# A change to a kernel

A Trainium2 kernel in Tile for eight cores. Each change is traced through the code before it is run; then its result is given, and at the end why.

## The inputs

From the reference program:

~~~python
D_MODEL = 2048
BATCH = 1
SEQ = 1024
DEPTH = 1
CTX_LEN = 256
GRID_W = 64
MIX_WIDTH = D_MODEL
POOL_WIDTH = MIX_WIDTH // 2
SSM_WIDTH = MIX_WIDTH - POOL_WIDTH
POOL_WINDOWS = (2, 4, 8, 16)
POOL_GROUPS = len(POOL_WINDOWS)
POOL_GROUP_W = POOL_WIDTH // POOL_GROUPS
SSM_GROUP_CH = 16
SSM_GROUPS = SSM_WIDTH // SSM_GROUP_CH
SSM_STATE = 64
DT_MIN = 1e-3
DT_MAX = 1e-1
EPS = 1e-6
kernel_name = "hybrid_pool_s5_prefix_dit_block"
_drawn_inputs = setup_float32
def setup_float32(seed: int = 0) -> dict:
    key = jax.random.key(0)
    k = jax.random.split(key, 24)
    nrm = jax.random.normal
    D, G, N, H = D_MODEL, SSM_GROUPS, SSM_STATE, SSM_GROUP_CH
    n_idx = jnp.arange(N, dtype=jnp.float32)
    return {
        "x": nrm(k[0], (BATCH, SEQ, D), jnp.float32),
        "c": nrm(k[1], (BATCH, D), jnp.float32),
        "ctx": nrm(k[2], (BATCH, CTX_LEN, D), jnp.float32),
        "c_ctx": nrm(k[3], (D,), jnp.float32),
        "ada_w": nrm(k[4], (DEPTH, D, 3 * D), jnp.float32) * (0.5 * D ** -0.5),
        "ada_b": 0.01 * nrm(k[5], (DEPTH, 3 * D), jnp.float32),
        "norm_g": 1.0 + 0.01 * nrm(k[6], (DEPTH, D), jnp.float32),
        "in_w": nrm(k[7], (DEPTH, D, 2 * MIX_WIDTH), jnp.float32) * D ** -0.5,
        "pool_w": nrm(k[8], (DEPTH, POOL_GROUPS, POOL_GROUP_W, POOL_GROUP_W), jnp.float32) * POOL_GROUP_W ** -0.5,
        "pool_scale": 1.0 + 0.1 * nrm(k[9], (DEPTH, POOL_WIDTH), jnp.float32),
        "s5_lam_re": -0.5 + 0.01 * nrm(k[10], (DEPTH, 2, G, N), jnp.float32),
        "s5_lam_im": jnp.pi * n_idx + 0.01 * nrm(k[11], (DEPTH, 2, G, N), jnp.float32),
        "s5_log_dt": jax.random.uniform(k[12], (DEPTH, 2, G), jnp.float32,
                                        minval=math.log(DT_MIN), maxval=math.log(DT_MAX)),
        "s5_b_re": nrm(k[13], (DEPTH, 2, G, N, H), jnp.float32) * (2 * H) ** -0.5,
        "s5_b_im": nrm(k[14], (DEPTH, 2, G, N, H), jnp.float32) * (2 * H) ** -0.5,
        "s5_c_re": nrm(k[15], (DEPTH, 2, G, H, N), jnp.float32) * N ** -0.5,
        "s5_c_im": nrm(k[16], (DEPTH, 2, G, H, N), jnp.float32) * N ** -0.5,
        "s5_d": nrm(k[17], (DEPTH, SSM_WIDTH), jnp.float32),
        "glu_w": nrm(k[18], (DEPTH, SSM_WIDTH, 2 * SSM_WIDTH), jnp.float32) * SSM_WIDTH ** -0.5,
        "glu_b": 0.01 * nrm(k[19], (DEPTH, 2 * SSM_WIDTH), jnp.float32),
        "out_w": nrm(k[20], (DEPTH, MIX_WIDTH, D), jnp.float32) * MIX_WIDTH ** -0.5,
        "final_g": 1.0 + 0.01 * nrm(k[21], (D,), jnp.float32),
    }
def setup_float32(seed=0):
    import zlib
    import numpy as np
    out = dict(_drawn_inputs(seed))
    spreads = {}
    factors = {'ctx': 64.0,
     'c_ctx': 64.0,
     'ada_b': 8.0,
     'norm_g': 31.402,
     'pool_scale': 4.068,
     's5_lam_re': 64.0,
     's5_lam_im': 54.392,
     's5_log_dt': 64.0,
     's5_b_re': 64.0,
     's5_b_im': 64.0,
     's5_c_re': 64.0,
     's5_c_im': 64.0,
     'glu_b': 64.0,
     'final_g': 29.898}
    for name, (base, spread) in spreads.items():
        noise = np.random.default_rng([zlib.crc32(name.encode()), seed]).standard_normal(out[name].shape)
        drawn = base * np.exp(spread * noise) if base else spread * noise
        out[name] = __import__('jax').numpy.asarray(drawn.astype(out[name].dtype))
    for name, factor in factors.items():
        out[name] = (out[name] * factor).astype(out[name].dtype)
    return out
def setup_inputs():
    return {k: jnp.asarray(v).astype(jnp.bfloat16) for k, v in setup_float32(0).items()}
~~~

## The kernel

This version passes the check below. Parts that the changes do not touch are left out, as marked.

~~~python
import math
import ml_dtypes
import numpy as np
import concourse.bass as bass
import concourse.tile as tile
from concourse import mybir
from concourse.replica_groups import get_dma_mask_from_physical, logical_to_physical_core_id, CoreAddress
BF = mybir.dt.bfloat16
F32 = mybir.dt.float32
ACT = mybir.ActivationFunctionType
OP = mybir.AluOpType
GROUPS = [list(range(8))]
EPS = 1e-6
MAGIC = 12582912.0
TWO_PI = 6.2831845
def input_shard_spec():
    A = ("core_a", "core_b", "hbm")
    return {
        "x": (None, A, None),
        "ctx": (None, A, None),
# ... lines 21 to 54 left out
            return np.clip(t + h, 0, n) - np.clip(t - h, 0, n)
        cc = (cnt(16)[:, None] * cnt(64)[None, :]).reshape(128, 8)
        small[core, :, 0:8] = -cc
        small[core, :, 8:24] = 1.0 / cnt(16)
        small[core, :, 24:88] = 1.0 / cnt(64)
    return strip.reshape(8, 128, 1136), small
SHARE = {
    "adaS": "A0", "adaG": "A0", "bpa0": "A0", "adaH": "A1", "bpa1": "A1",
    "w_ps": "W0", "bsaP0": "W0", "w_zz": "W1", "bsaP1": "W1",
# ... lines 64 to 70 stand in the diff
ENG = mybir.EngineType
def kernel(tc, ins, outs):
    with tc.manual_schedule(engines={ENG.PE, ENG.Pool, ENG.SP, ENG.DVE, ENG.Activation}):
        _body(tc, ins, outs)
def _body(tc, ins, outs):
    nc = tc.nc
    V, S, G, PE, SY = nc.vector, nc.scalar, nc.gpsimd, nc.tensor, nc.sync
    half = np.arange(128) < 64
    k8 = np.arange(8)
# ... lines 80 to 83 left out
    iota_d = nc.inline_tensor(np.tile(np.arange(160), (128, 1)).astype(np.float32), "iota_c")
# ... lines 85 to 88 left out
    with tc.sbuf_pool(name="sb", bufs=1) as sb, tc.psum_pool(name="ps", bufs=8) as pp:
        def T(shape, dt, name, tag=None):
            return sb.tile(shape, dt, name=name, tag=tag or SHARE.get(name, name))
        def edge(inst, dep, kind):
            tc.add_manual_dep(inst.ins, dep.ins.name, mybir.DependencyInfo(kind, mybir.DependencyReason.DATA), reason="issue order")
            return inst
        def after(inst, dep):
            return edge(inst, dep, mybir.DependencyClass.Sync)
        def bank(name, dt=F32):
            return pp.tile([128, 512 if dt == F32 else 1024], dt, name=name, tag="bank")
        xr = T([128, 2048], BF, "xr")
        cr = T([32, 2048], BF, "cr")
        cv = T([128, 2, 2], BF, "cv")
        etab = T([128, 18], F32, "etab")
        iota = T([128, 160], F32, "iota")
        ident = T([128, 128], BF, "ident")
# ... lines 105 to 109 left out
        w_ps = T([128, 16, 2, 128], BF, "w_ps")
# ... lines 111 to 117 left out
        one = T([128, 1], F32, "one")
        hpi = T([128, 1], F32, "hpi")
        warm = T([128, 1], F32, "warm")
        Qxt = T([128, 2, 8, 15, 16], BF, "Qx")
        Qx = [Qxt[:, 0], Qxt[:, 1]]
        xaf = [T([128, 4128], BF, f"xa{j}") for j in range(4)]
        xa = [t[:, 0:4096].rearrange("p (r f) -> p r f", r=8) for t in xaf]
        aw = ins["ada_w"][0].rearrange("(k p) c -> p k c", p=128)
        iw = ins["in_w"][0].rearrange("(k p) c -> p k c", p=128)
        S.dma_start(out=cv[:, :, 0], in_=ins["c"][0].rearrange("(k p) -> p k", p=128))
        S.dma_start(out=cv[:, :, 1], in_=ins["c_ctx"][:].rearrange("(k p) -> p k", p=128))
        SY.dma_start(out=xr[:], in_=ins["x"][0])
        G.memset(one[:], 1.0)
        G.memset(rowsA[:], 0.0)
        SY.dma_start(out=ident[:], in_=ident_d[:])
        SY.dma_start(out=rowsA[0:8, :].rearrange("g (d n) -> g d n", d=2), in_=ins["s5_lam_re"][0].rearrange("d g n -> g d n"))
        SY.dma_start(out=rowsA[8:16, :].rearrange("g (d n) -> g d n", d=2), in_=ins["s5_lam_im"][0].rearrange("d g n -> g d n"))
        SY.dma_start(out=ldt[:], in_=ins["s5_log_dt"][0].rearrange("d g -> g d"))
        SY.dma_start(out=adaS[:], in_=aw[:, :, 2048:4096])
        SY.dma_start(out=etab[:], in_=table_d[:])
        SY.dma_start(out=adaH[:], in_=aw[:, :, 0:2048])
        SY.dma_start(out=rowsB[0:16, :], in_=ins["norm_g"][0].rearrange("(j p) -> j p", p=128))
        SY.dma_start(out=rowsB[16:48, :], in_=ins["ada_b"][0, 0:4096].rearrange("(j p) -> j p", p=128))
        pid = SY.partition_id()
        G.memset(ones[:], 1.0)
        for t in xaf:
            G.memset(t[:, 4096:4128], 0.0)
        S.activation(out=warm[:], in_=one[:], func=ACT.Sqrt)
        V.memset(hpi[:], math.pi / 2)
# ... lines 147 to 151 left out
        def inv_rms(ss, n, name):
            rin = T([128, 1], F32, name + "_rin")
            V.tensor_scalar(out=rin[0:n, :], in0=ss[0:n, :], scalar1=1.0 / 2048, scalar2=EPS, op0=OP.mult, op1=OP.add)
# ... lines 155 to 157 left out
        V.tensor_copy(out=rowsA[32:40, :].rearrange("g (d n) -> g d n", d=2), in_=ldt[:].unsqueeze(2).broadcast_to([8, 2, 64]))
        b = bank("colp", BF)
        PE.transpose(b[:, 0:40], rowsA[:], ident[0:40, 0:40])
        cols = T([128, 40], F32, "cols")
        V.tensor_copy(out=cols[:], in_=b[:, 0:40])
# ... lines 163 to 167 left out
        S.activation(out=th[:], in_=cvf, func=ACT.Tanh, scale=0.5)
        lre, lim, ldc = cols[:, 0:8], cols[:, 8:16], cols[:, 32:40]
        dt = T([128, 8], F32, "dt")
        S.activation(out=dt[:], in_=ldc, func=ACT.Exp)
        for h in range(4):
            V.tensor_scalar(out=xn[:, 512 * h:512 * h + 512], in0=xr[:, 512 * h:512 * h + 512], scalar1=rin[:], scalar2=None, op0=OP.mult)
        xt = [T([128, 16, 4, 8], BF, f"xt{j}") for j in range(4)]
        ct = T([128, 16, 32], BF, "ct")
        ca = T([128, 8, 16, 32], BF, "ca")
        xtp = []
        for j in range(4):
            b = bank(f"xtp{j}", BF)
            for q in range(4):
                PE.transpose(b[:, 128 * q:128 * q + 128], xn[:, 128 * (4 * j + q):128 * (4 * j + q) + 128], ident[:])
            xtp.append(b)
        def xt_copy(e, j):
            return e(out=xt[j][:].rearrange("p c k e -> p k c e"), in_=xtp[j][:, 0:512].rearrange("p (k c e) -> p k c e", k=4, c=16))
        xt_copy(S.copy, 0)
        V.tensor_scalar(out=th[:], in0=th[:], scalar1=1.0, scalar2=0.5, op0=OP.add, op1=OP.mult)
        sc = T([128, 2, 2], BF, "sc")
        V.tensor_tensor(out=sc[:].rearrange("p a b -> p (a b)"), in0=th[:], in1=cvf, op=OP.mult)
        ar = T([128, 8], F32, "ar")
        rho = T([128, 8], F32, "rho")
        V.tensor_tensor(out=ar[:], in0=lre, in1=dt[:], op=OP.mult)
        V.tensor_tensor(out=rho[:], in0=lim, in1=dt[:], op=OP.mult)
        ang = T([128, 8, 18], F32, "ang")
        mag = T([128, 8, 18], F32, "mag")
        tmpa = T([128, 8, 18], F32, "tmpa")
        tmp8 = T([128, 8], F32, "tmp8")
        eb = etab[:].unsqueeze(1).broadcast_to([128, 8, 18])
        V.tensor_tensor(out=mag[:], in0=ar[:].unsqueeze(2).broadcast_to([128, 8, 18]), in1=eb, op=OP.mult)
        V.tensor_scalar(out=rho[:], in0=rho[:], scalar1=1.0 / (2.0 * math.pi), scalar2=None, op0=OP.mult)
        def frac(eng, out, in_, tmp):
            eng.tensor_scalar(out=tmp, in0=in_, scalar1=MAGIC, scalar2=MAGIC, op0=OP.add, op1=OP.subtract)
            eng.tensor_tensor(out=out, in0=in_, in1=tmp, op=OP.subtract)
        S.activation(out=mag[:], in_=mag[:], func=ACT.Exp)
        frac(V, rho[:], rho[:], tmp8[:])
        V.tensor_tensor(out=ang[:], in0=rho[:].unsqueeze(2).broadcast_to([128, 8, 18]), in1=eb, op=OP.mult)
        frac(V, ang[:], ang[:], tmpa[:])
        absa = T([128, 8, 18], F32, "absa")
        V.scalar_tensor_tensor(out=absa[:], in0=ang[:], scalar=0.25, in1=ang[:], op0=OP.is_gt, op1=OP.subtract)
        shp = T([128, 64], F32, "shp")
        def ada(src, i):
            b = bank(f"ada{i}")
            first = None
            for j in range(16):
                for k in range(2):
# ... lines 215 to 247 stand in the diff
        den = T([128, 8], F32, "den")
        t0 = T([128, 8], F32, "t0")
        t1 = T([128, 8], F32, "t1")
        t2 = T([128, 8], F32, "t2")
        fr = T([128, 8], F32, "fr")
        fi = T([128, 8], F32, "fi")
        V.tensor_tensor(out=den[:], in0=lre, in1=lre, op=OP.mult)
        V.tensor_tensor(out=t0[:], in0=lim, in1=lim, op=OP.mult)
        V.tensor_tensor(out=den[:], in0=den[:], in1=t0[:], op=OP.add)
        V.reciprocal(out=den[:], in_=den[:])
        V.tensor_scalar(out=t0[:], in0=Are[:, :, 16], scalar1=-1.0, scalar2=None, op0=OP.add)
        V.tensor_tensor(out=t1[:], in0=t0[:], in1=lre, op=OP.mult)
        V.tensor_tensor(out=t2[:], in0=Aim[:, :, 16], in1=lim, op=OP.mult)
        V.tensor_tensor(out=t1[:], in0=t1[:], in1=t2[:], op=OP.add)
        V.tensor_tensor(out=fr[:], in0=t1[:], in1=den[:], op=OP.mult)
        V.tensor_tensor(out=t1[:], in0=Aim[:, :, 16], in1=lre, op=OP.mult)
        V.tensor_tensor(out=t2[:], in0=t0[:], in1=lim, op=OP.mult)
        V.tensor_tensor(out=t1[:], in0=t1[:], in1=t2[:], op=OP.subtract)
        V.tensor_tensor(out=fi[:], in0=t1[:], in1=den[:], op=OP.mult)
        s3 = [128, 8, 16]
        bbr = T(s3, F32, "bbr")
        bbi = T(s3, F32, "bbi")
        u0 = T(s3, F32, "u0")
        b = bank("colb", BF)
        PE.transpose(b[:, 0:48], rowsB[:], ident[0:48, 0:48])
        colb = T([128, 48], F32, "colb")
        V.tensor_copy(out=colb[:], in_=b[:, 0:48])
        Cr = T([128, 8, 16], BF, "Cr")
        Ci = T([128, 8, 16], BF, "Ci")
        nCi = T([128, 8, 16], BF, "nCi")
        mod = T([128, 2, 16, 2], F32, "mod")
        rt = T([128, 8, 160], F32, "rt")
        rtu = T([128, 8, 160], F32, "rtu")
        CT = T([128, 8, 160], BF, "CT")
        ST = T([128, 8, 160], BF, "ST")
        DD = T([128, 8, 8, 16], BF, "DD")
        R8 = T([128, 8, 160], F32, "R8")
        s4 = [128, 8, 8, 16]
        eQr, eQi, ePr, ePi = Are[:, :, 0:8], Aim[:, :, 0:8], Are[:, :, 8:16], Aim[:, :, 8:16]
        m0 = T(s4, F32, "m0")
        m1 = T(s4, F32, "m1")
        m0p = T(s4, F32, "m0p")
        m1p = T(s4, F32, "m1p")
        Qc = [T(s4, BF, "Qcr"), T(s4, BF, "Qci")]
        Pm = [T(s4, BF, "Pr"), T(s4, BF, "Pni")]
        def outer(e, ta, tb, out, A0, B0, A1, B1, op):
            def ex(a):
                return a.unsqueeze(3).broadcast_to(s4)
            def bx(x):
                return x.unsqueeze(2).broadcast_to(s4)
            e.tensor_tensor(out=ta, in0=ex(A0), in1=bx(B0), op=OP.mult)
            e.tensor_tensor(out=tb, in0=ex(A1), in1=bx(B1), op=OP.mult)
            yield None
            yield e.tensor_tensor(out=out, in0=ta, in1=tb, op=op)
        def xchg(outs_, ins_, sem, pattern, gather):
            cc_.remote_dma_broadcast_einops(outs_, ins_, remote_sem=sem, **{"repeat" if gather else "rearrange": pattern})
            cc_.wait_inc(sem, 16, acquire=[outs_])
        def xkv(k):
            return xa[k // 4].rearrange("p r (c k e) -> p k (r c) e", k=4, e=8)[:, k % 4]
        def modulate(j):
# ... lines 308 to 315 stand in the diff
        def spread(i):
            S.copy(out=Qx[i][0:64, :, 0:8], in_=Qc[i][0:64])
            S.copy(out=Qx[i][64:128, :, 7:15], in_=Qc[i][64:128])
        with tc.collective(replica_groups=GROUPS, shared_outs=[sg[:], ca[:]] + xa, sems=6) as cc_:
            def xgather(j):
                xchg(xa[j], xt[j][:].rearrange("p c k e -> p (c k e)"), cc_.sems[2 + j], "R p f -> S p R f", True)
# ... lines 322 to 337 stand in the diff
            V.tensor_tensor(out=u0[:], in0=Bi[:], in1=fib, op=OP.mult)
            V.tensor_tensor(out=bbr[:], in0=bbr[:], in1=u0[:], op=OP.subtract)
            V.tensor_tensor(out=bbi[:], in0=Bi[:], in1=frb, op=OP.mult)
# ... lines 341 to 346 stand in the diff
                PE.transpose(b[:, 128 * i:128 * i + 128], crow[:, i], ident[:])
            V.tensor_copy(out=Cr[:].rearrange("p a b -> p (a b)"), in_=b[:, 0:128])
# ... lines 349 to 383 stand in the diff
            for g4 in range(4):
                for i in range(2):
# ... lines 386 to 419 stand in the diff
            for k in range(8):
                o = (g % 4) * 128 + k * 16
                for i in range(2):
                    lw = Qx[i][:, g].rearrange("p e c -> p (e c)")[:, (7 - k) * 16:(7 - k) * 16 + 128]
                    PE.matmul(tts[g // 4][:, o:o + 16], lw, (Cr, nCi)[i][:, g], start=i == 0, stop=i == 1)
        def toeplitz_add(gh):
            t = TT[:, 4 * gh:4 * gh + 4].rearrange("p a b -> p (a b)")
# ... lines 427 to 438 stand in the diff
        gw = T([128, 8, 2, 128], BF, "gw")
        rows2 = T([32, 128], BF, "rows2")
        fgb = T([128, 256], BF, "fgb")
        pw = T([128, 4, 2, 256], BF, "pw")
        ow = T([128, 16, 256], BF, "ow")
        for z in range(2):
            d = SY.dma_start(out=w_z[z], in_=iw[:, :, bass.ds(pid * 128 + 2048 + 1024 * z, 128)])
            if z == 0:
                after(d, qlast)
        SY.dma_start(out=smallc[:], in_=small_d[bass.ds(pid, 1)].squeeze(0))
        SY.dma_start(out=strip[:].rearrange("p a b -> p (a b)"), in_=strip_d[bass.ds(pid, 1)].squeeze(0))
        SY.dma_start(out=rows2[0:16, :], in_=ins["ada_b"][0, 4096:6144].rearrange("(j p) -> j p", p=128))
        SY.dma_start(out=rows2[16:24, :], in_=ins["pool_scale"][0].rearrange("(j p) -> j p", p=128))
        for y in range(2):
            SY.dma_start(out=rows2[24 + 4 * y:28 + 4 * y, :], in_=ins["glu_b"][0, 1024 * y:1024 * y + 1024].rearrange("(j p) -> j p", p=128)[bass.ds(pid, 1), :].broadcast_to([4, 128]))
        SY.dma_start(out=adaG[:], in_=aw[:, :, 4096:6144])
        for y in range(2):
            SY.dma_start(out=gw[:, :, y], in_=ins["glu_w"][0].rearrange("(k p) c -> p k c", p=128)[:, :, bass.ds(pid * 128 + 1024 * y, 128)])
        SY.dma_start(out=pw[:], in_=ins["pool_w"][0].rearrange("q (i p) c -> p q i c", p=128))
        SY.dma_start(out=ow[:], in_=ins["out_w"][0].rearrange("(k p) c -> p k c", p=128))
        SY.dma_start(out=fgb[:], in_=ins["final_g"][bass.ds(pid * 256, 256)].partition_broadcast(128))
        invc = T([128, 16, 64], F32, "invc")
        G.tensor_tensor(out=invc[:], in0=smallc[:, 8:24].unsqueeze(2).broadcast_to([128, 16, 64]), in1=smallc[:, 24:88].unsqueeze(1).broadcast_to([128, 16, 64]), op=OP.mult)
        Vt = T([128, 2, 8, 160], BF, "Vt")
        R8v = R8[:].rearrange("p a b -> p (a b)")
        def summaries(gh):
            for g in range(4 * gh, 4 * gh + 4):
                b = bank(f"vps{g}")
                for i in range(2):
                    o = 160 * i
                    PE.matmul(b[0:64, o:o + 160], QT[:, g, i, 0:64], U[:, g, :], start=True, stop=True)
                    PE.matmul(b[64:128, o:o + 32], QT[:, g, i, 64:128], U[:, g, 31::-1], start=True, stop=True)
                    PE.matmul(b[64:128, o + 32:o + 160], QT[:, g, i, 64:128], U[:, g, 159:31:-1], start=True, stop=True)
                (V.tensor_copy if g in (1, 3) else S.copy)(out=Vt[:, :, g, :], in_=b[:, 0:320].rearrange("p (i c) -> p i c", i=2))
# ... lines 473 to 476 left out
        def scan(gh):
            q = slice(4 * gh, 4 * gh + 4)
            ctb = CT[:, q].unsqueeze(1).broadcast_to([128, 2, 4, 160])
            V.tensor_tensor(out=w1[:, :, q], in0=Vt[:, :, q], in1=ctb, op=OP.mult)
            V.tensor_tensor(out=w2[:, 0, q], in0=Vt[:, 1, q], in1=ST[:, q], op=OP.mult)
            V.tensor_tensor(out=w2[:, 1, q], in0=Vt[:, 0, q], in1=ST[:, q], op=OP.mult)
            V.tensor_tensor(out=w1[:, 0, q], in0=w1[:, 0, q], in1=w2[:, 0, q], op=OP.add)
            V.tensor_tensor(out=w1[:, 1, q], in0=w1[:, 1, q], in1=w2[:, 1, q], op=OP.subtract)
            for i in range(2):
                V.tensor_tensor_scan(out=gs[:, i, q].rearrange("p a b -> p (a b)"), data0=R8v[:, 640 * gh:640 * gh + 640],
                                     data1=w1[:, i, q].rearrange("p a b -> p (a b)"), initial=0.0, op0=OP.mult, op1=OP.add)
            V.tensor_tensor(out=w1[:, :, q], in0=gs[:, :, q], in1=ctb, op=OP.mult)
            V.tensor_tensor(out=w2[:, 0, q], in0=gs[:, 1, q], in1=ST[:, q], op=OP.mult)
            V.tensor_tensor(out=w2[:, 1, q], in0=gs[:, 0, q], in1=ST[:, q], op=OP.mult)
            for i, op in ((0, OP.subtract), (1, OP.add)):
                V.tensor_tensor(out=hs[0:64, i, q], in0=w1[0:64, i, q, 31:159], in1=w2[0:64, i, q, 31:159], op=op)
                V.tensor_tensor(out=hs[64:128, i, q], in0=w1[64:128, i, q, 158:30:-1], in1=w2[64:128, i, q, 158:30:-1], op=op)
        y_sb = T([128, 8, 8, 16], BF, "y_sb")
        def readout(gh):
            b = bank(f"yps{gh}")
            n = 0
            for g4 in range(4):
                g = 4 * gh + g4
                o = b[:, 128 * g4:128 * g4 + 128]
                for lw, rw in ((U[:, g, 32:160], TT[:, g]), (hs[:, 0, g], Pm[0][:, g].rearrange("p k c -> p (k c)")), (hs[:, 1, g], Pm[1][:, g].rearrange("p k c -> p (k c)"))):
                    PE.matmul(o, lw, rw, start=n == 0, stop=n == 11)
                    n += 1
            S.activation(out=y_sb[:, :, 4 * gh:4 * gh + 4, :].rearrange("p k g h -> p g k h"),
                         in_=b[:].rearrange("p (g k h) -> p g k h", g=4, k=8), func=ACT.Gelu_apprx_tanh)
        zs = [T([128, 1024], BF, f"zs{z}") for z in range(2)]
        def z_part(z):
            acc = [bank(f"zp{z}{h}") for h in range(2)]
            for k in range(16):
                for h in range(2):
                    PE.matmul(acc[h][:], w_z[z][:, k], xkv(k)[:, 64 * h:64 * h + 64], start=k == 0, stop=k == 15)
            return acc
        def z_silu(z, acc):
            zt = T([128, 2, 512], F32, f"zt{z}")
            for h in range(2):
                S.activation(out=zt[:, h], in_=acc[h][:], func=ACT.Tanh, scale=0.5)
                V.scalar_tensor_tensor(out=zs[z][:, 512 * h:512 * h + 512], in0=zt[:, h], scalar=1.0, in1=acc[h][:], op0=OP.add, op1=OP.mult)
        summaries(0)
        summaries(1)
        upc = T([128, 2, 8, 128], BF, "upc")
        up, ucnt = upc[:, 0], upc[:, 1]
        for q in range(4):
            src = ups[q][:].rearrange("p (k w c) -> p w k c", k=2, w=2)[:, 0]
            S.copy(out=up[:, 2 * q:2 * q + 2], in_=src)
            for i in range(2):
                S.mul(out=ucnt[:, 2 * q + i], in_=src[:, i], mul=smallc[:, 2 * q + i:2 * q + i + 1])
# ... lines 527 to 533 stand in the diff
        win = [bank(f"win{h}") for h in range(2)]
        for h in range(2):
            for e in range(8):
                PE.matmul(win[h][:], up[:, e], strip[:, 8 * h:8 * h + 8, 7 - e:71 - e], start=e == 0, stop=False)
            for e in range(8):
                PE.matmul(win[h][:].rearrange("p (j e) -> p e j", e=8)[:, e], ucnt[:, e], ident[:, 64 * h:64 * h + 64], start=False, stop=e == 7)
        wn = T([128, 1024], BF, "wn")
        mT = T([128, 1024], BF, "mT")
        for h in range(2):
            S.copy(out=wn[:, 512 * h:512 * h + 512], in_=win[h][:])
            G.tensor_tensor(out=mT[:, 512 * h:512 * h + 512], in0=wn[:, 512 * h:512 * h + 512], in1=invc[:, 8 * h:8 * h + 8].rearrange("p a b -> p (a b)"), op=OP.mult)
        b = bank("ada2")
        for j in range(16):
            for k in range(2):
                PE.matmul(b[:, j:j + 1], adaG[:, k, 128 * j:128 * j + 128], sc[:, k, 0:1], start=k == 0, stop=k == 1)
        gp = T([128, 16], F32, "gp")
        S.copy(out=gp[:], in_=b[:, 0:16])
        b = bank("colp2", BF)
        PE.transpose(b[:, 0:32], rows2[:], ident[0:32, 0:32])
        cols2 = T([128, 32], F32, "cols2")
        S.copy(out=cols2[:], in_=b[:, 0:32])
        hb = T([128, 1], F32, "hb")
        S.mul(out=hb[:], in_=cols2[:, 28:29], mul=0.5)
        S.activation(out=warm[:], in_=one[:], func=ACT.Gelu_apprx_tanh)
        gg = T([128, 8, 16], F32, "gg")
# ... lines 559 to 597 stand in the diff
        vpid = nc.s_assert_within(V.partition_id(), min_val=0, max_val=7)
        gdg = T([128, 2, 128], BF, "gdg")
        for i in range(2):
            V.tensor_scalar(out=gdg[:, i], in0=ident[:], scalar1=gcl[:, bass.ds(2 * vpid + i, 1)], scalar2=None, op0=OP.mult)
        zp = z_part(1)
        z_silu(1, zp)
        del zp
        b = bank("gbc")
        PE.matmul(b[:, 0:256], ones[:], gdg[:].rearrange("p a b -> p (a b)"), start=True, stop=True)
        gbc = T([128, 2, 256], BF, "gbc_sb")
        V.tensor_scalar(out=gbc[:, 0], in0=b[:, 0:256], scalar1=0.5, scalar2=None, op0=OP.mult)
# ... lines 609 to 633 stand in the diff
        sst = T([128, 8], F32, "sst")
        eps = T([128, 1], F32, "eps")
        V.memset(eps[:], EPS)
        def out_block(r):
            b = bank(f"ops{r}")
            for k in range(16):
                lw = bpa[k // 4][:, r, k % 4] if k < 8 else bsa[r // 2][:, k - 8, 128 * (r % 2):128 * (r % 2) + 128]
                PE.matmul(b[:, 0:256], lw, ow[:, k], start=k == 0, stop=k == 15)
            vr = v[:, r % 4]
            V.tensor_tensor(out=vr, in0=b[:, 0:256], in1=xres[:, r], op=OP.add)
            S.activation(out=vj[:], in_=vr, func=ACT.Square, accum_out=sst[:, r:r + 1])
            S.copy(out=fin[:, r, 256:257], in_=sst[:, r:r + 1])
            V.tensor_tensor(out=fin[:, r, 0:256], in0=vr, in1=fgb[:], op=OP.mult)
        def send(r):
            G.tensor_tensor(out=fin[:, r, 257:258], in0=sst[:, r:r + 1], in1=fin[:, r, 256:257], op=OP.subtract)
            rv = recv[r // 2][:, r % 2]
            for arm in tc.SwitchCoreId([mybir.EngineType.Pool], n=128):
                pnc, rid, mask = _route(arm, 0)
                cc_.remote_dma(rv[:, arm.logical % 8], fin[:, r], remote_sem=cc_.sems[r], pid=pnc, routing_id=rid, dma_engine_mask=mask)
                if arm.logical % 8 == 0:
                    cc_.wait_inc(cc_.sems[r], sum(_engines(arm, c) for c in range(8)), acquire=[rv])
        rs = T([128, 8], F32, "rs")
        def finish(r):
            rv = recv[r // 2][:, r % 2]
            o = rs[:, r:r + 1]
            V.tensor_reduce(out=o, in_=rv[:, :, 256:258], axis=mybir.AxisListType.XY, op=OP.add)
            V.tensor_scalar(out=o, in0=o, scalar1=0.0, scalar2=None, op0=OP.max)
            S.activation(out=o, in_=o, func=ACT.Sqrt, scale=1.0 / 2048, bias=eps[:])
        def scale(r):
            rv = recv[r // 2][:, r % 2]
# ... lines 664 to 675 stand in the diff
            scale(r)
~~~

## The check

Each version is built for the chip and then run in the instruction-level simulator with its race detector on. The run must end, and the outputs must be finite and agree with the reference within bounds. A version can fail by a data race, a semaphore race, a deadlock, NaN or inf, wrong values, a read of memory that it has not written, or a refusal by the build. The simulator fills memory that was never written with NaN and refuses most reads of bytes that still belong to an earlier tile. Tile gives a tile its slot at its first write; tiles of one tag take their slots in the order in which the code first writes them, while other ready work may be reordered; a deadlock over slots is found when the kernel is built.

## Change 1, to the kernel above

~~~diff
--- before.py
+++ after.py
@@ -64,7 +64,7 @@
     "xa0": "X0", "xa1": "X1", "xa2": "X2", "xa3": "X3",
     "ca": "CA", "ow": "CA", "cn": "CN", "gw": "CN",
     "rt": "R0", "w1": "R0", "v": "R0", "rtu": "R1", "w2": "R1", "m0": "M0", "Vt": "M0", "m1": "M1", "hs": "M1",
-    "Qx": "QX", "Qcr": "QC0", "y_sb": "YS", "wn": "YS", "zt0": "XN", "zt1": "XN", "mA": "QC0", "Qci": "QC1", "zA": "QC1", "DD": "DD", "bp": "DD",
+    "Qx": "QX", "Qcr": "QC0", "y_sb": "YS", "wn": "YS", "zt0": "XN", "zt1": "XN", "mA": "QC0", "Qci": "QC1", "zA": "QC1", "DD": "DD", "bp": "DD", "hct": "J",
     "u_sb": "US", "zs0": "US", "ucT": "UC", "zs1": "UC", "QT": "QT", "xres": "QT", "xr": "XR", "fin": "XR",
     "yT0": "xt0", "yT1": "xt1", "sgm": "xt2", "yg": "xt3", "junk": "J", "m0p": "J", "invc": "J", "cr": "CR", "m1p": "XN", "pw": "CR", "xn": "XN", "upc": "XN",
 }
@@ -215,33 +215,30 @@
                     m = PE.matmul(b[:, 2 * j:2 * j + 2], src[:, k, 128 * j:128 * j + 128], sc[:, k], start=k == 0, stop=k == 1)
                     first = first or m
             return b, first
+        iw4 = ins["in_w"][0].rearrange("(k p) (w c) -> p k w c", p=128, c=1024)
         def load_ps(j, dep):
             ks = slice(4 * j, 4 * j + 4)
-            for w in range(2):
-                d = SY.dma_start(out=w_ps[:, ks, w], in_=iw[:, ks, bass.ds(pid * 128 + 1024 * w, 128)])
-                if w == 0 and dep is not None:
-                    after(d, dep)
+            d = SY.dma_start(out=w_ps[:, ks], in_=iw4[:, ks, 0:2, bass.ds(pid * 128, 128)])
+            if dep is not None:
+                after(d, dep)
         bS, _ = ada(adaS, 0)
         bH, mH = ada(adaH, 1)
         load_ps(0, mH)
+        SY.dma_start(out=iota[:], in_=iota_d[:])
         for d in range(2):
             SY.dma_start(out=Br[64 * d:64 * d + 64], in_=ins["s5_b_re"][0, d].rearrange("g n c -> n g c"))
             SY.dma_start(out=Bi[64 * d:64 * d + 64], in_=ins["s5_b_im"][0, d].rearrange("g n c -> n g c"))
         for i, nm in enumerate(("s5_c_re", "s5_c_im")):
             SY.dma_start(out=crow[:, i].rearrange("p (d n) -> p d n", d=2), in_=ins[nm][0].rearrange("d g h n -> (g h) d n"))
         SY.dma_start(out=drow[:], in_=ins["s5_d"][0].partition_broadcast(128))
+        SY.dma_start(out=cr[:], in_=ins["ctx"][0])
         load_ps(1, None)
-        SY.dma_start(out=cr[:], in_=ins["ctx"][0])
-        SY.dma_start(out=iota[:], in_=iota_d[:])
         V.tensor_copy(out=shp[:, 0:32], in_=bS[:, 0:32])
-        for j in range(1, 4):
-            xt_copy(V.tensor_copy, j)
         sg = T([128, 8, 64], F32, "sg")
         Are = T([128, 8, 18], F32, "Are")
         Aim = T([128, 8, 18], F32, "Aim")
         S.activation(out=Aim[:], in_=ang[:], func=ACT.Sin, scale=TWO_PI)
         S.activation(out=Are[:], in_=absa[:], func=ACT.Sin, scale=-TWO_PI, bias=hpi[:])
-        S.activation(out=warm[:], in_=one[:], func=ACT.Sqrt)
         S.copy(out=shp[:, 32:64], in_=bH[:, 0:32])
         V.tensor_tensor(out=Are[:], in0=Are[:], in1=mag[:], op=OP.mult)
         V.tensor_tensor(out=Aim[:], in0=Aim[:], in1=mag[:], op=OP.mult)
@@ -308,8 +305,8 @@
             for k in range(4 * j, 4 * j + 4):
                 V.tensor_scalar(out=xkv(k), in0=xkv(k), scalar1=mod[:, 0, k, 0:1], scalar2=mod[:, 1, k, 0:1], op0=OP.mult, op1=OP.add)
         ups = [bank(f"ups{h}") for h in range(4)]
-        def proj(j):
-            for k in range(4 * j, 4 * j + 4):
+        def proj(j, n=4, s=0):
+            for k in range(4 * j + s, 4 * j + n):
                 xv = xkv(k)
                 for e in range(8):
                     PE.matmul(ups[e // 2][:, 256 * (e % 2):256 * (e % 2) + 256], xv[:, :, e], w_ps[:, k].rearrange("p a b -> p (a b)"), start=k == 0 and e % 2 == 0, stop=k == 15 and e % 2 == 1)
@@ -322,16 +319,20 @@
             xgather(0)
             xchg(sg[:], shp[:], cc_.sems[0], "R p f -> S p R f", True)
             G.memset(Qxt[:].rearrange("p a b c d -> p (a b c d)").bitcast(F32), 0.0)
-            xgather(1)
-            xgather(2)
             gcol, adab = colb[:, 0:16], colb[:, 16:48]
             V.tensor_reduce(out=mod[:].rearrange("p i a b -> p (i a b)"), in_=sg[:].rearrange("p r f -> p f r"), axis=mybir.AxisListType.X, op=OP.add)
             V.tensor_tensor(out=mod[:, 0], in0=mod[:, 0], in1=adab[:, 16:32].unsqueeze(2).broadcast_to([128, 16, 2]), op=OP.add)
             V.tensor_tensor(out=mod[:, 1], in0=mod[:, 1], in1=adab[:, 0:16].unsqueeze(2).broadcast_to([128, 16, 2]), op=OP.add)
-            modc = V.scalar_tensor_tensor(out=mod[:, 0], in0=mod[:, 0], scalar=1.0, in1=gcol.unsqueeze(2).broadcast_to([128, 16, 2]), op0=OP.add, op1=OP.mult)
+            V.scalar_tensor_tensor(out=mod[:, 0], in0=mod[:, 0], scalar=1.0, in1=gcol.unsqueeze(2).broadcast_to([128, 16, 2]), op0=OP.add, op1=OP.mult)
+            for j in range(1, 4):
+                for k in range(4):
+                    m = S.activation(out=xt[j][:, :, k], in_=xtp[j][:, 128 * k:128 * k + 128].rearrange("p (c e) -> p c e", e=8), func=ACT.Identity,
+                                     scale=mod[:, 0, 4 * j + k, 0:1], bias=mod[:, 1, 4 * j + k, 0:1])
+                    if k == 0 and j > 1:
+                        load_ps(j, m)
+                xgather(j)
+            G.tensor_tensor(out=rt[:], in0=ang[:, :, 17:18].broadcast_to([128, 8, 160]), in1=iota[:].unsqueeze(1).broadcast_to([128, 8, 160]), op=OP.mult)
             modulate(0)
-            load_ps(2, modc)
-            load_ps(3, None)
             proj(0)
             frb, fib = fr[:].unsqueeze(2).broadcast_to(s3), fi[:].unsqueeze(2).broadcast_to(s3)
             V.tensor_tensor(out=bbr[:], in0=Br[:], in1=frb, op=OP.mult)
@@ -341,6 +342,10 @@
             V.tensor_tensor(out=u0[:], in0=Br[:], in1=fib, op=OP.mult)
             V.tensor_tensor(out=bbi[:], in0=bbi[:], in1=u0[:], op=OP.add)
             c_ss = square_sum(cr[:], 32, "rc")
+            frac(V, rt[:], rt[:], rtu[:])
+            V.scalar_tensor_tensor(out=rtu[:], in0=rt[:], scalar=0.25, in1=rt[:], op0=OP.is_gt, op1=OP.subtract)
+            S.activation(out=ST[:], in_=rt[:], func=ACT.Sin, scale=TWO_PI)
+            S.activation(out=CT[:], in_=rtu[:], func=ACT.Sin, scale=-TWO_PI, bias=hpi[:])
             cin = inv_rms(c_ss, 32, "rc")
             b = bank("crowp", BF)
             for i in range(2):
@@ -349,35 +354,32 @@
             V.tensor_copy(out=Ci[:].rearrange("p a b -> p (a b)"), in_=b[:, 128:256])
             V.tensor_scalar(out=nCi[:], in0=Ci[:], scalar1=-1.0, scalar2=None, op0=OP.mult)
             V.tensor_scalar(out=cn[:], in0=cr[:], scalar1=cin[0:32, :], scalar2=None, op0=OP.mult)
+            S.copy(out=R8[:], in_=mag[:, :, 17:18].broadcast_to([128, 8, 160]))
+            qi = outer(G, m0p[:], m1p[:], Qc[1][:], eQr, bbi[:], eQi, bbr[:], OP.add)
+            next(qi)
+            qlast = next(qi)
+            for _ in outer(V, m0[:], m1[:], Qc[0][:], eQr, bbr[:], eQi, bbi[:], OP.subtract):
+                pass
+            proj(1)
+            proj(2, 2)
             b = bank("ctp", BF)
             for q in range(16):
                 PE.transpose(b[:, 32 * q:32 * q + 32], cn[:, 128 * q:128 * q + 128], ident[0:32, 0:32])
-            S.copy(out=ct[:].rearrange("p a b -> p (a b)"), in_=b[:, 0:512])
-            S.copy(out=R8[:], in_=mag[:, :, 17:18].broadcast_to([128, 8, 160]))
-            qi = outer(G, m0p[:], m1p[:], Qc[1][:], eQr, bbi[:], eQi, bbr[:], OP.add)
-            next(qi)
-            xgather(3)
-            qlast = next(qi)
+            cs = [128, 16, 32]
+            hct = T(cs, F32, "hct")
+            V.tensor_tensor(out=hct[:], in0=b[:, 0:512].rearrange("p (a b) -> p a b", a=16), in1=mod[:, 0, :, 1:2].broadcast_to(cs), op=OP.mult)
+            V.tensor_tensor(out=ct[:], in0=hct[:], in1=mod[:, 1, :, 1:2].broadcast_to(cs), op=OP.add)
             xchg(ca[:], ct[:], cc_.sems[1], "R p k t -> S p R k t", True)
         G.memset(R8[:, :, 0:1], 0.0)
-        G.tensor_tensor(out=rt[:], in0=ang[:, :, 17:18].broadcast_to([128, 8, 160]), in1=iota[:].unsqueeze(1).broadcast_to([128, 8, 160]), op=OP.mult)
-        for Z in (outer(V, m0[:], m1[:], Qc[0][:], eQr, bbr[:], eQi, bbi[:], OP.subtract),
-                  outer(G, m0p[:], m1p[:], Pm[0][:], ePr, Cr[:], ePi, Ci[:], OP.subtract),
+        for Z in (outer(G, m0p[:], m1p[:], Pm[0][:], ePr, Cr[:], ePi, Ci[:], OP.subtract),
                   outer(G, m0p[:], m1p[:], Pm[1][:], ePr, nCi[:], ePi, Cr[:], OP.subtract)):
             for _ in Z:
                 pass
         G.tensor_tensor(out=DD[:], in0=ident[:].rearrange("p (k h) -> p k h", k=8).unsqueeze(1).broadcast_to([128, 8, 8, 16]),
                         in1=drow[:].rearrange("p (g h) -> p g h", g=8).unsqueeze(2).broadcast_to([128, 8, 8, 16]), op=OP.mult)
+        spread(1)
         spread(0)
-        spread(1)
-        modulate(1)
-        proj(1)
-        frac(V, rt[:], rt[:], rtu[:])
-        modulate(2)
-        proj(2)
-        V.scalar_tensor_tensor(out=rtu[:], in0=rt[:], scalar=0.25, in1=rt[:], op0=OP.is_gt, op1=OP.subtract)
-        S.activation(out=ST[:], in_=rt[:], func=ACT.Sin, scale=TWO_PI)
-        S.activation(out=CT[:], in_=rtu[:], func=ACT.Sin, scale=-TWO_PI, bias=hpi[:])
+        proj(2, 4, 2)
         QT = T([128, 8, 2, 128], BF, "QT")
         for gh in range(2):
             b = bank(f"qtp{gh}", BF)
@@ -386,34 +388,29 @@
                     o = (g4 * 2 + i) * 128
                     PE.transpose(b[:, o:o + 128], Qc[i][:, 4 * gh + g4].rearrange("p k c -> p (k c)"), ident[:])
             (S.copy if gh else V.tensor_copy)(out=QT[:, 4 * gh:4 * gh + 4].rearrange("p a b c -> p (a b c)"), in_=b[:])
-        modulate(3)
         hc = ca
-        for k in range(16):
-            if k % 8 < 3:
-                S.activation(out=hc[:, :, k], in_=ca[:, :, k], func=ACT.Identity, scale=mod[:, 0, k, 1:2], bias=mod[:, 1, k, 1:2])
-            else:
-                V.tensor_scalar(out=hc[:, :, k], in0=ca[:, :, k], scalar1=mod[:, 0, k, 1:2], scalar2=mod[:, 1, k, 1:2], op0=OP.mult, op1=OP.add)
-        proj(3)
-        u_sb = T([128, 8, 8, 16], BF, "u_sb")
-        for q in range(4):
-            (V.tensor_copy if q % 2 else S.copy)(out=u_sb[:, :, 2 * q:2 * q + 2, :].rearrange("p g k c -> p k g c"),
-                                                in_=ups[q][:].rearrange("p (k w g c) -> p w k g c", k=2, w=2, g=8)[:, 1])
+        proj(3, 2)
         ucp = bank("ucp")
         for k in range(16):
             PE.matmul(ucp[:, 0:256], w_ps[:, k, 1], hc[:, :, k], start=k == 0, stop=k == 15)
         uc = T([128, 8, 32], BF, "uc")
         S.copy(out=uc[:].rearrange("p e (r c) -> p r c e", r=8), in_=ucp[:, 0:256].rearrange("p (r c e) -> p r c e", r=8, e=8))
+        proj(3, 4, 2)
+        b = bank("uctp", BF)
+        for e in range(8):
+            PE.transpose(b[0:32, 128 * e:128 * e + 128], uc[:, e], ident[:])
+        ucT = T([32, 8, 8, 16], BF, "ucT")
+        u_sb = T([128, 8, 8, 16], BF, "u_sb")
+        for q in range(4):
+            (V.tensor_copy if q % 2 else S.copy)(out=u_sb[:, :, 2 * q:2 * q + 2, :].rearrange("p g k c -> p k g c"),
+                                                in_=ups[q][:].rearrange("p (k w g c) -> p w k g c", k=2, w=2, g=8)[:, 1])
+        V.tensor_copy(out=ucT[:].rearrange("p g k c -> p k g c"), in_=b[0:32, :].rearrange("p (k g c) -> p k g c", k=8, g=8))
         U = T([128, 8, 160], BF, "U")
         b = bank("utp", BF)
         for g in range(8):
             PE.transpose(b[:, 128 * g:128 * g + 128], u_sb[:, g].rearrange("p k c -> p (k c)"), ident[:])
         V.tensor_copy(out=U[:, 0:4, 32:160], in_=b[:, 0:512].rearrange("p (g c) -> p g c", g=4))
         S.copy(out=U[:, 4:8, 32:160], in_=b[:, 512:1024].rearrange("p (g c) -> p g c", g=4))
-        b = bank("uctp", BF)
-        for e in range(8):
-            PE.transpose(b[0:32, 128 * e:128 * e + 128], uc[:, e], ident[:])
-        ucT = T([32, 8, 8, 16], BF, "ucT")
-        V.tensor_copy(out=ucT[:].rearrange("p g k c -> p k g c"), in_=b[0:32, :].rearrange("p (k g c) -> p k g c", k=8, g=8))
         TT = T([128, 8, 128], BF, "TT")
         tts = [bank("ttp0")]
         def toeplitz(g):
@@ -427,12 +424,10 @@
             S.copy(out=t, in_=tts[gh][:])
             G.tensor_tensor(out=t, in0=t, in1=DD[:, 4 * gh:4 * gh + 4].rearrange("p a b c -> p (a b c)"), op=OP.add)
         toeplitz(0)
-        toeplitz(1)
         b = bank("uctp2", BF)
         for g in range(8):
             PE.transpose(b[:, 32 * g:32 * g + 32], ucT[:, g].rearrange("p k c -> p (k c)"), ident[0:32, 0:32])
         S.copy(out=U[:, :, 0:32], in_=b[:, 0:256].rearrange("p (g c) -> p g c", g=8))
-        toeplitz(2)
         adaG = T([128, 2, 2048], BF, "adaG")
         smallc = T([128, 88], F32, "smallc")
         strip = T([128, 16, 71], BF, "strip")
@@ -527,7 +522,7 @@
         scan(0)
         scan(1)
         tts.append(bank("ttp1"))
-        for g in range(3, 8):
+        for g in range(1, 8):
             toeplitz(g)
         for gh in range(2):
             toeplitz_add(gh)
@@ -559,39 +554,37 @@
         xres = T([128, 8, 256], BF, "xres")
         mA = T([128, 8, 128], BF, "mA")
         zA = T([128, 8, 128], BF, "zA")
-        zp = z_part(0)
-        z_silu(0, zp)
-        del zp
-        with tc.collective(replica_groups=GROUPS, shared_outs=[zA[:], xres[:], gg[:], mA[:]], sems=4) as cc_:
+        ya = [T([128, 8, 512], BF, f"ya{h}") for h in range(2)]
+        bpa = [T([128, 8, 4, 128], BF, f"bpa{h}") for h in range(2)]
+        with tc.collective(replica_groups=GROUPS, shared_outs=[zA[:], xres[:], gg[:], mA[:]] + [t[:] for t in ya + bpa], sems=8) as cc_:
             xchg(xres[:], xr[:].rearrange("p (s f) -> p s f", s=8), cc_.sems[1], "R p S f -> S p R f", False)
             xchg(mA[:], mT[:].rearrange("p (s t) -> p s t", s=8), cc_.sems[3], "R p S t -> S p R t", False)
             xchg(gg[:], gp[:], cc_.sems[2], "R p f -> S p R f", True)
+            zp = z_part(0)
+            z_silu(0, zp)
+            del zp
             xchg(zA[:], zs[0][:].rearrange("p (s t) -> p s t", s=8), cc_.sems[0], "R p S t -> S p R t", False)
-        readout(0)
-        readout(1)
-        yT = [T([128, 512], BF, f"yT{h}") for h in range(2)]
-        b = bank("ytp", BF)
-        for e in range(8):
-            PE.transpose(b[:, 128 * e:128 * e + 128], y_sb[:, e].rearrange("p g h -> p (g h)"), ident[:])
-        for h in range(2):
-            (V.tensor_copy if h else S.copy)(out=yT[h][:].rearrange("p (c e) -> p e c", e=8), in_=b[:].rearrange("p (e c) -> p e c", e=8)[:, :, 64 * h:64 * h + 64])
-        ya = [T([128, 8, 512], BF, f"ya{h}") for h in range(2)]
-        with tc.collective(replica_groups=GROUPS, shared_outs=[t[:] for t in ya], sems=2) as cc_:
+            readout(0)
+            readout(1)
+            yT = [T([128, 512], BF, f"yT{h}") for h in range(2)]
+            b = bank("ytp", BF)
+            for e in range(8):
+                PE.transpose(b[:, 128 * e:128 * e + 128], y_sb[:, e].rearrange("p g h -> p (g h)"), ident[:])
             for h in range(2):
-                xchg(ya[h][:], yT[h][:], cc_.sems[h], "R p f -> S p R f", True)
-        bp = T([128, 8, 128], BF, "bp")
-        pbk = [bank(f"pbk{h}") for h in range(2)]
-        for j in range(8):
-            q, o = j // 2, j % 2
-            for i in range(2):
-                PE.matmul(pbk[j // 4][:, 128 * (j % 4):128 * (j % 4) + 128], pw[:, q, i, 128 * o:128 * o + 128], mA[:, 2 * q + i], start=i == 0, stop=i == 1)
-        psc = cols2[:, 16:24]
-        for j in range(8):
-            V.scalar_tensor_tensor(out=bp[:, j], in0=pbk[j // 4][:, 128 * (j % 4):128 * (j % 4) + 128], scalar=psc[:, j:j + 1], in1=zA[:, j], op0=OP.mult, op1=OP.mult)
-        bpa = [T([128, 8, 4, 128], BF, f"bpa{h}") for h in range(2)]
-        with tc.collective(replica_groups=GROUPS, shared_outs=[t[:] for t in bpa], sems=2) as cc_:
+                (V.tensor_copy if h else S.copy)(out=yT[h][:].rearrange("p (c e) -> p e c", e=8), in_=b[:].rearrange("p (e c) -> p e c", e=8)[:, :, 64 * h:64 * h + 64])
             for h in range(2):
-                xchg(bpa[h][:], bp[:, 4 * h:4 * h + 4], cc_.sems[h], "R p k t -> S p R k t", True)
+                xchg(ya[h][:], yT[h][:], cc_.sems[4 + h], "R p f -> S p R f", True)
+            bp = T([128, 8, 128], BF, "bp")
+            pbk = [bank(f"pbk{h}") for h in range(2)]
+            for j in range(8):
+                q, o = j // 2, j % 2
+                for i in range(2):
+                    PE.matmul(pbk[j // 4][:, 128 * (j % 4):128 * (j % 4) + 128], pw[:, q, i, 128 * o:128 * o + 128], mA[:, 2 * q + i], start=i == 0, stop=i == 1)
+            psc = cols2[:, 16:24]
+            for j in range(8):
+                V.scalar_tensor_tensor(out=bp[:, j], in0=pbk[j // 4][:, 128 * (j % 4):128 * (j % 4) + 128], scalar=psc[:, j:j + 1], in1=zA[:, j], op0=OP.mult, op1=OP.mult)
+            for h in range(2):
+                xchg(bpa[h][:], bp[:, 4 * h:4 * h + 4], cc_.sems[6 + h], "R p k t -> S p R k t", True)
         gcl = T([128, 16], F32, "gcl")
         V.tensor_reduce(out=gcl[:], in_=gg[:].rearrange("p r f -> p f r"), axis=mybir.AxisListType.X, op=OP.add)
         V.tensor_tensor(out=gcl[:], in0=gcl[:], in1=cols2[:, 0:16], op=OP.add)
@@ -609,25 +602,7 @@
         V.tensor_scalar(out=gbc[:, 1], in0=b[:, 0:256], scalar1=0.25, scalar2=None, op0=OP.mult)
         for h in range(2):
             V.tensor_tensor(out=ow[:, 8 * h:8 * h + 8], in0=ow[:, 8 * h:8 * h + 8], in1=gbc[:, h:h + 1].broadcast_to([128, 8, 256]), op=OP.mult)
-        bs = [T([128, 256], BF, f"bs{q}") for q in range(4)]
-        bsaP = [T([128, 2, 8, 256], BF, f"bsaP{i}") for i in range(2)]
-        bsa = [bsaP[q // 2][:, q % 2] for q in range(4)]
-        for h in range(2):
-            gb = [bank(f"glu{h}{y}") for y in range(2)]
-            for y in (1, 0):
-                for k in range(8):
-                    PE.matmul(gb[y][:], gw[:, k, y], ya[h][:, k], start=k == 0, stop=k == 7)
-            sgm = T([128, 512], BF, "sgm")
-            yg = T([128, 512], BF, "yg")
-            S.activation(out=sgm[:], in_=gb[1][:], func=ACT.Tanh, scale=0.5, bias=hb[:])
-            V.scalar_tensor_tensor(out=yg[:], in0=gb[0][:], scalar=cols2[:, 24:25], in1=zs[1][:, 512 * h:512 * h + 512], op0=OP.add, op1=OP.mult)
-            for q in range(2):
-                V.scalar_tensor_tensor(out=bs[2 * h + q][:], in0=sgm[:, 256 * q:256 * q + 256], scalar=1.0, in1=yg[:, 256 * q:256 * q + 256], op0=OP.add, op1=OP.mult)
-        with tc.collective(replica_groups=GROUPS, shared_outs=bsa, sems=4) as cc_:
-            for q in range(4):
-                xchg(bsa[q], bs[q][:], cc_.sems[q], "R p f -> S p R f", True)
         recv = [t[:].rearrange("p (i r f) -> p i r f", i=2, r=8) for t in xaf]
-        S.activation(out=warm[:], in_=one[:], func=ACT.Sqrt)
         fin = T([128, 8, 258], BF, "fin")
         v = T([128, 4, 256], F32, "v")
         vj = T([128, 256], BF, "vj")
@@ -664,12 +639,29 @@
             V.reciprocal(out=rs[:, r:r + 1], in_=rs[:, r:r + 1])
             V.tensor_scalar(out=rv[:, :, 0:256], in0=rv[:, :, 0:256], scalar1=rs[:, r:r + 1], scalar2=None, op0=OP.mult)
             SY.dma_start(out=outs[0][0, 128 * r:128 * r + 128].rearrange("t (q f) -> t q f", q=8), in_=rv[:, :, 0:256])
-        with tc.collective(replica_groups=GROUPS, shared_outs=recv, sems=8) as cc_:
+        bs = [T([128, 256], BF, f"bs{q}") for q in range(4)]
+        bsaP = [T([128, 2, 8, 256], BF, f"bsaP{i}") for i in range(2)]
+        bsa = [bsaP[q // 2][:, q % 2] for q in range(4)]
+        with tc.collective(replica_groups=GROUPS, shared_outs=bsa + recv, sems=12) as cc_:
+            for h in range(2):
+                gb = [bank(f"glu{h}{y}") for y in range(2)]
+                for y in (1, 0):
+                    for k in range(8):
+                        PE.matmul(gb[y][:], gw[:, k, y], ya[h][:, k], start=k == 0, stop=k == 7)
+                sgm = T([128, 512], BF, "sgm")
+                yg = T([128, 512], BF, "yg")
+                S.activation(out=sgm[:], in_=gb[1][:], func=ACT.Tanh, scale=0.5, bias=hb[:])
+                V.scalar_tensor_tensor(out=yg[:], in0=gb[0][:], scalar=cols2[:, 24:25], in1=zs[1][:, 512 * h:512 * h + 512], op0=OP.add, op1=OP.mult)
+                for q in range(2):
+                    V.scalar_tensor_tensor(out=bs[2 * h + q][:], in0=sgm[:, 256 * q:256 * q + 256], scalar=1.0, in1=yg[:, 256 * q:256 * q + 256], op0=OP.add, op1=OP.mult)
+                    xchg(bsa[2 * h + q], bs[2 * h + q][:], cc_.sems[8 + 2 * h + q], "R p f -> S p R f", True)
+            S.activation(out=warm[:], in_=one[:], func=ACT.Sqrt)
             for r in range(8):
+                if r > 1:
+                    finish(r - 2)
                 out_block(r)
                 send(r)
                 if r > 1:
-                    finish(r - 2)
                     scale(r - 2)
         for r in (6, 7):
             finish(r)
~~~

### Trace

1. The hunks, in order.
   - Hunk 1 adds `"hct": "J"`, so hct joins junk, m0p and invc on a one-slot tag (`sbuf_pool(name="sb", bufs=1)`).
   - Hunk 2 makes `load_ps` one DMA per j through `iw4`. It moves the iota and cr loads, drops the three `xt_copy(V.tensor_copy, j)` calls and drops a warm Sqrt.
   - Hunk 3 gives `proj` a sub-range.
   - Hunk 4 modulates xt1..3 before their gathers. It moves the rt product on Pool, and load_ps(2) and load_ps(3).
   - Hunk 5 moves the frac and Sin work for ST and CT.
   - Hunk 6 moves the Qc outers and proj(1), (2,2). It adds hct and a modulated ct before the ca exchange, and leaves the Pm outers after the collective.
   - Hunk 7 drops the modulation of ca, and moves proj(3), uc, u_sb and ucT.
   - Hunks 8 and 9 move toeplitz(1), (2).
   - Hunk 10 merges three collectives into one with 8 semaphores.
   - Hunks 11 and 12 merge the glu gather with the final collective (12 semaphores) and put finish(r-2) before out_block(r).

2. `load_ps`: does the single DMA fill the same bytes? `w_ps[:, ks]` is [128,4,2,128]. The view `iw4` splits 4096 columns into w = 0..3 and c = 0..1023, and `iw4[:, ks, 0:2, bass.ds(pid * 128, 128)]` is [128,4,2,128] at column 1024w + 128·pid + c. The old source was `pid * 128 + 1024 * w`. The columns agree, and c reaches at most 7·128+127 = 1023. Steps past dim 0 on the SBUF side stay inside the partition, as the Trainium skill's SBUF page requires. Closed.

3. Loads 2 and 3: for j = 2 and 3 with k = 0, `load_ps(j, m)` adds a Sync edge from an ACT instruction to an SP DMA. The ACT instruction needs mod and xtp, neither of which waits on a later SP load: mod needs sg and colb, and rowsB was loaded earlier. No cycle here.

4. Modulated gather: is x modulated exactly once? modulate(0) still acts on the gathered xa0. For j = 1..3 the ACT writes `xt[j][:, :, k]` with scale and bias `mod[:, 0/1, 4*j+k, 0:1]`, and modulate(1..3) are gone. The input slice [128,128], viewed as (c e) with e = 8, gives [128,16,8], which matches `xt[j][:, :, k]`. The index 4j+k is the chunk transposed into quarter k of xtp[j]. mod is complete on V before these reads. The values are the same up to bf16 rounding. Closed.

5. PSUM slots: xtp1..3 now live until those activations. Before the first ups write the code needs colp, xtp0..3, ada0, ada1 and colb, which is eight banks. colp is released by the cols copy. ups0 is first written in proj(0), after every xtp reader in code order, so the four ups banks take freed slots. crowp and ctp then fit beside ups. Nothing printed makes PE hold back a release that xtp needs. Closed.

6. rt and iota: iota's DMA is issued before `G.tensor_tensor(out=rt[:]...iota...)`, and ang is final by then. rtu is written by frac as scratch and then by the scalar_tensor_tensor, both on V. CT and ST read them through tracked dependencies. Closed.

7. Tag J: does hct get its slot? The code's first writes on J are junk (its definition is left out), m0p, hct, invc. m0p is the single tile `m0p = T(s4, F32, "m0p")`. Its accesses in the new code are:
   - `qi = outer(G, m0p[:], m1p[:], Qc[1][:]...)`, both `next(qi)` calls, before hct;
   - `outer(G, m0p[:], m1p[:], Pm[0][:]...)` and the same for `Pm[1]`, after the collective, hence after hct.
   
   hct's first write is `V.tensor_tensor(out=hct[:], ...)`, between those two groups. With one slot for J, hct receives it only when m0p is released, and the release depends on all of m0p's accessors, the Pm products included.

8. Could the Pm products run first and free the slot? Their inputs are ePr, ePi, Cr, Ci and nCi, all written by V before hct, so the data would permit it. The order on Pool decides. After hct the code has `V.tensor_tensor(out=ct[:], in0=hct[:], ...)`, then `xchg(ca[:], ct[:], cc_.sems[1], ...)`, then `G.memset(R8[:, :, 0:1], 0.0)`, then the Pm products on G.
   
   The collective's sends are Pool work: `xchg` issues them through `cc_.remote_dma_broadcast_einops`. The kernel runs under `tc.manual_schedule(engines={ENG.PE, ENG.Pool, ENG.SP, ENG.DVE, ENG.Activation})`, so every engine keeps code order.

9. The cycle, followed round:
   - V's hct write waits for slot J, that is, for m0p's release.
   - m0p's release waits for the last Pm[1] product on Pool.
   - That product stands behind `xchg(ca[:], ct[:], ...)` on Pool.
   - The xchg reads ct.
   - ct is written by V from hct, the instruction that waits.
   
   Four waits close on themselves. It does not depend on timing or on which core runs. The tile sizes do not help: hct is 16·32·4 = 2048 B and m0p is 8·8·16·4 = 4096 B, but they share one slot whatever their sizes.

10. Did the old order have this cycle? There the ca modulation wrote in place in `hc = ca`, with no tile on J between m0p's first use and the Pm products. junk's use at `c_ss = square_sum(cr[:], 32, "rc")` comes before m0p's first write, and invc's comes after the Pm products. The added hct is the only tile inside m0p's lifetime. The suspicion stands.

11. m1p on XN: its neighbours are xn, upc, zt0 and zt1. xn is last read by the xtp transposes, long before m1p. zt0 and upc come after Pm. No tile is interposed there. For M0 and M1, Vt and hs come after the V outer on m0 and m1. Closed.

12. hct's operands: in0 is the bf16 PSUM bank ctp, 512 columns viewed as (16,32). in1 is `mod[:, 0, :, 1:2].broadcast_to(cs)`, which is [128,16,1] widened. Only one tensor comes from PSUM, so the PSUM page's limit for VectorE is met.

13. The ring for ctp: the four ups banks and ctp make five. uctp, ucp and utp follow within eight. Closed.

14. Merged collective: semaphores 0..3 are as before, 4+h serves ya and 6+h serves bpa, so each index has one use out of 8. bpa0 takes A0 after adaG's reads in ada2, and bpa1 takes A1 after adaH's. bp takes DD after toeplitz_add. pw and mA are ready. Closed.

15. Final collective: semaphores 0..7 serve send and 8..11 serve the bsa gathers, for a total of 12. bsaP0 takes W0 after w_ps's last read in the ucp matmuls, and bsaP1 takes W1 after z_part(1), which comes earlier. recv reuses xaf, whose last xkv reads are also in z_part(1). finish(r-2) before out_block(r) only moves V and ACT work that waits for send(r-2). Closed.

16. Weighing: the remaining places close on the printed lines. The hct slot is a cycle on every schedule that keeps Pool's code order, and it is met while the kernel is being scheduled, before any simulated instruction. The one thing that could lift it is a scheduler that hoists the Pm products over the exchange on Pool, which manual_schedule rules out. The forecast is a slot deadlock found at the build.

Verdict before the run: it deadlocks (chance of passing: 8 in 100).

### Result

The version deadlocked.

~~~text
concourse.bass_interp.DeadlockException: Deadlock detected!
Tile hct_522 (needed by I-523, InstTensorTensor from kernel.py::370) is waiting for a slot of tag 'J' of pool 'sb' (bufs=1); all of that tag's slots are held by m0p_346.
Tile ow_690 (needed by I-703, InstDMACopy from kernel.py::453) is waiting for a slot of tag 'CA' of pool 'sb' (bufs=1); all of that tag's slots are held by ca_178.
If the tiles on a line above must be live at the same time, raise bufs= for their tag or give some of them another tag.
Core 0, ins I-524, InstTensorTensor from kernel.py::371 deadlocked waiting for instruction I-523, InstTensorTensor from kernel.py::370 to complete in instruction I-524
Core 0, ins I-525, InstRemoteDMABroadcastHostgenTriggerAnt from kernel.py::300 deadlocked waiting for instruction I-524, InstTensorTensor from kernel.py::371 to complete in instruction I-525
Core 0, ins I-526, InstRemoteWaitInc from kernel.py::301 deadlocked waiting for instruction I-525, InstRemoteDMABroadcastHostgenTriggerAnt from kernel.py::300 to complete in instruction I-526
Core 0, ins I-527, InstMemset from kernel.py::373 deadlocked waiting for instruction I-526, InstRemoteWaitInc from kernel.py::301 to start in instruction I-527
Core 0, ins I-528, InstTensorTensor from kernel.py::295 deadlocked waiting for instruction I-527, InstMemset from kernel.py::373 to start in instruction I-528
Core 0, ins I-529, InstTensorTensor from kernel.py::296 deadlocked waiting for instruction I-528, InstTensorTensor from kernel.py::295 to start in instruction I-529
Core 0, ins I-530, InstTensorTensor from kernel.py::298 deadlocked waiting for instruction I-529, InstTensorTensor from kernel.py::296 to complete in instruction I-530
Core 0, ins I-530, InstTensorTensor from kernel.py::298 deadlocked waiting for instruction I-528, InstTensorTensor from kernel.py::295 to complete in instruction I-530
[cut]
~~~

## Trying a fix

Steps 7 to 9 found this fault: hct_522, needed by I-523, waits for tag J held by m0p_346, and I-524 to I-530 are their Pool chain. hct needs a slot free before Pm; on CR, cr is finished and pw comes later. The message is cut.

~~~diff
--- before.py
+++ after.py
@@ -65,5 +65,5 @@
     "ca": "CA", "ow": "CA", "cn": "CN", "gw": "CN",
     "rt": "R0", "w1": "R0", "v": "R0", "rtu": "R1", "w2": "R1", "m0": "M0", "Vt": "M0", "m1": "M1", "hs": "M1",
-    "Qx": "QX", "Qcr": "QC0", "y_sb": "YS", "wn": "YS", "zt0": "XN", "zt1": "XN", "mA": "QC0", "Qci": "QC1", "zA": "QC1", "DD": "DD", "bp": "DD", "hct": "J",
+    "Qx": "QX", "Qcr": "QC0", "y_sb": "YS", "wn": "YS", "zt0": "XN", "zt1": "XN", "mA": "QC0", "Qci": "QC1", "zA": "QC1", "DD": "DD", "bp": "DD", "hct": "CR",
     "u_sb": "US", "zs0": "US", "ucT": "UC", "zs1": "UC", "QT": "QT", "xres": "QT", "xr": "XR", "fin": "XR",
     "yT0": "xt0", "yT1": "xt1", "sgm": "xt2", "yg": "xt3", "junk": "J", "m0p": "J", "invc": "J", "cr": "CR", "m1p": "XN", "pw": "CR", "xn": "XN", "upc": "XN",
~~~

The last printed read of cr makes cn, whose transposes feed hct, so CR frees without Pool reaching Pm. The sum into ct then releases hct for pw. hct takes 2048 bytes where cr and pw each take 4096, so SBUF does not grow. The ow wait should fall with the cycle. The risk is a race or slot fault in the merged collectives that the deadlock hid. Chance of passing: 83 in 100.

The patched version was refused by the build.

~~~text
ValueError: Unable to balance aps with more than 3 dims for APs w_ps_113 and in_w with shapes [128, 8, 1, 128] and [128, 4, 2, 128]; aps [[4096, 128], [128, 8], [1, 1], [1, 128]] and [[4096, 128], [524288, 4], [1024, 2], [1, 128]]
Generated at kernel.py:221
ant_traceback:   File "test.py", line 546, in test_kernel
_ret = kernel(tc, ins, outs)
File "kernel.py", line 74, in kernel
_body(tc, ins, outs)
File "kernel.py", line 226, in _body
load_ps(0, mH)
File "kernel.py", line 221, in load_ps
d = SY.dma_start(out=w_ps[:, ks], in_=iw4[:, ks, 0:2, bass.ds(pid * 128, 128)])
[cut]
~~~

### A second try, on top of the first

The first cause stands unrefuted; another fault now shows. The build refuses the DMA at line 221, reached from load_ps(0, mH). w_ps_113 is contiguous over k and w, so its side reduces to 8 rows of 128. The in_w side steps 524288 for the 4 values of k and 1024 for the 2 values of w, which do not merge: partition, k, w and column make four dimensions, more than the 3 that can be balanced. Step 2 checked only bytes. The single DMA of hunk 2 set this off, and loads 1 to 3 share it. A repair must drop one dimension; one DMA for each w leaves three, with both w_ps and iw sliced alike. The message is cut.

~~~diff
--- before.py
+++ after.py
@@ -216,10 +216,10 @@
                     first = first or m
             return b, first
-        iw4 = ins["in_w"][0].rearrange("(k p) (w c) -> p k w c", p=128, c=1024)
         def load_ps(j, dep):
             ks = slice(4 * j, 4 * j + 4)
-            d = SY.dma_start(out=w_ps[:, ks], in_=iw4[:, ks, 0:2, bass.ds(pid * 128, 128)])
-            if dep is not None:
-                after(d, dep)
+            for w in range(2):
+                d = SY.dma_start(out=w_ps[:, ks, w], in_=iw[:, ks, bass.ds(pid * 128 + 1024 * w, 128)])
+                if w == 0 and dep is not None:
+                    after(d, dep)
         bS, _ = ada(adaS, 0)
         bH, mH = ada(adaH, 1)
~~~

Each load now has partition, k and column on both sides, the form that the passing kernel used, and fills the same bytes. The edge on w = 0 also holds back w = 1, because SP keeps code order. Eight DMAs replace four and no space is added. The moved load order stays. The remaining risk is in hct's slot and the merged collectives, which have not yet been run in the simulator. Chance of passing: 80 in 100.

The patched version passed the check.

The pass confirms that neither fault is left and that the merged collectives hold in the simulator; the patched version was not run on a chip. Both repairs cure their faults. They give up hunk 2's single DMA per load. A tag of its own for `hct` would also break the cycle, if SBUF has 2048 bytes per partition to spare. "I-524 to I-530 are their Pool chain": I-524 is the VectorE write of `ct`. "Step 2 checked only bytes": it also checked the SBUF-side steps.

## Why change 1 failed

Tag J has one slot (`bufs=1`), and a tile waiting for it needs the holder's last use to finish. The kernel before the change modulated `ca` in place, so no J tile was first written between `m0p`'s uses.

A second rule decides `load_ps`: a DMA whose two sides must be balanced may keep no more than three dimensions. Before the change each DMA fixed w, which left partition, k and column.

On a chip. The build stops while the instructions are being ordered, so no program exists and nothing reaches a chip.

The trace in hindsight. The forecast of a slot deadlock was right, and steps 7 to 9 decided it.

Step 2 was closed too early. Its column arithmetic holds, but the build refuses the access pattern, which the deadlock hid in the first run. So step 16's "the remaining places close on the printed lines" is false as well.

Step 9 says "Four waits close on themselves", but its list has five links. Step 15 says "after w_ps's last read in the ucp matmuls"; the last read is in `proj(3, 4, 2)`, which follows them for k = 14 and 15. Neither changes the cause.

Step 8's claim that `manual_schedule` keeps code order was a guess; the printed chain supports it for Pool. Step 10 placed junk's use in `square_sum`, whose body is left out. The failing run could not test the collectives of steps 14 and 15; the patched version keeps them unchanged and passes.

To carry over. When a new tile joins a one-slot tag, list every use of the tag's other tiles in code order: if one is used on both sides of the new tile's first write, check whether its later uses wait, through data or through an engine's order, for anything that depends on the new tile. When DMAs are merged, count the dimensions left on each side after contiguous ones are joined, as well as the bytes.
